# A change to a kernel

A Trainium2 kernel in Tile for eight cores. Each change is traced through the code before it is run; then its result is given, and at the end why.

## The inputs

From the reference program:

~~~python
D_MODEL = 1024
BATCH = 1
SEQ = 2048
DEPTH = 1
HEAD_DIM = 64
N_MIXERS = 4
GROUP_WIDTH = D_MODEL // N_MIXERS
GROUP_HEADS = GROUP_WIDTH // HEAD_DIM
CHUNK = 128
POOL_WINDOWS = (2, 4, 8, 16)
POOL_GROUPS = len(POOL_WINDOWS)
POOL_GROUP_DIM = GROUP_WIDTH // POOL_GROUPS
WINDOW = 128
SWA_Q_HEADS = GROUP_HEADS
SWA_KV_HEADS = 2
SWA_GROUP = SWA_Q_HEADS // SWA_KV_HEADS
SB_HEADS = GROUP_HEADS
SB_BLOCK = 128
N_BUCKETS = 32
MAX_DISTANCE = 128
D_FF = ((8 * D_MODEL // 3 + 255) // 256) * 256
EPS = 1e-6
IN_SIZES = (GROUP_WIDTH, GROUP_WIDTH, GROUP_WIDTH,
            GROUP_WIDTH, SWA_KV_HEADS * HEAD_DIM, SWA_KV_HEADS * HEAD_DIM,
            GROUP_WIDTH, GROUP_WIDTH, GROUP_WIDTH)
D_IN = sum(IN_SIZES)
kernel_name = "hybrid_parallel_headgroup_trunk"
_first_inputs = setup_float32
_narrow_inputs = setup_float32
~~~

The reference program's inputs, by name, type and shape, before any split over the cores:

~~~text
x: bfloat16 [1, 2048, 1024]
w_in: bfloat16 [1, 1024, 2048]
w_out: bfloat16 [1, 1024, 1024]
sgu_w: bfloat16 [1, 4, 128, 128]
sgu_b: bfloat16 [1, 4, 128]
pool_w: bfloat16 [1, 4, 64, 64]
pool_scale: bfloat16 [1, 256]
swa_sinks: bfloat16 [1, 4]
rel_bias: bfloat16 [32, 4]
mix_out_gain: bfloat16 [1, 1024]
norm_mix: bfloat16 [1, 1024]
norm_ffn: bfloat16 [1, 1024]
w_gate_up: bfloat16 [1, 1024, 5632]
w_down: bfloat16 [1, 2816, 1024]
norm_final: bfloat16 [1024]
~~~

## The kernel

This version passes the check below. Parts that the changes do not touch are left out, as marked.

~~~python
import math
import ml_dtypes
import numpy as np
from concourse import bass, mybir
from concourse.replica_groups import get_cc_xor_peer_info
BF = mybir.dt.bfloat16
F32 = mybir.dt.float32
F16 = mybir.dt.float16
AF = mybir.ActivationFunctionType
OP = mybir.AluOpType
AX = mybir.AxisListType
EPS = 1e-6
NEG = -1e30
WINS = (2, 4, 8, 16)
GROUPS = [list(range(8))]
def input_shard_spec():
    return {}
def _bucket(d):
    if d < 16:
        return d
    large = 16 + int(np.float32(np.log(np.float32(d) / np.float32(16.0))) / np.float32(math.log(8.0)) * np.float32(16))
    return min(large, 31)
def _tables():
    k = np.arange(128)
    ident = np.eye(128)
    anti = np.eye(128)[::-1]
    negu = -(k[:, None] >= k[None, :]).astype(np.float64)
    nego = -np.ones((128, 128))
    tril = (k[:, None] <= k[None, :]).astype(np.float64)
    c1 = np.concatenate([ident, anti, tril], axis=1)
    ch = np.concatenate([negu, nego], axis=1)
    wins = np.array([[WINS[2 * pr + p // 64] for p in range(128)] for pr in range(2)]).T[:, :, None]
    tok = np.arange(256)[None, None, :]
    c2 = []
    for c in range(8):
        i = np.arange(16)
        valid = k[:, None] < c + 8 * i[None, :]
        m = np.where(valid, 0.0, NEG)
        mm = np.tile(m, (1, 4))
        hz = np.full((128, 8), 0.0 if c == 0 else 1.0)
        inv = 1.0 / (np.minimum(tok + 1, wins) if c == 0 else wins + 0 * tok)
        neg = np.full((128, 8), NEG if c == 0 else 0.0)
        c2.append(np.concatenate([mm, hz, inv.reshape(128, 512), neg], axis=1))
    c2 = np.concatenate(c2, axis=0)
    oh = np.zeros((33, 384))
    for i in range(384):
        d = 255 - i
        if 0 <= d < 128:
            oh[_bucket(d), i] = 1.0
        else:
            oh[32, i] = NEG
    bf = ml_dtypes.bfloat16
    return c1.astype(bf), c2.astype(bf), oh.astype(bf), ch.astype(np.float16)
def kernel(tc, ins, outs):
    nc = tc.nc
    ds = bass.ds
    x = ins["x"][0]
    w_in = ins["w_in"][0].rearrange("(k p) n -> p k n", p=128)
# ... lines 59 to 62 left out
    c1d = nc.inline_tensor(c1n, name="tab1")
    c2d = nc.inline_tensor(c2n, name="tab2")
    ohd = nc.inline_tensor(ohn, name="tab3")
    chd = nc.inline_tensor(chn, name="tab4")
    pid = nc.partition_id()
    sb = tc.alloc_tile_pool(name="sb", bufs=1)
    ps = tc.alloc_tile_pool(name="ps", bufs=1, space=bass.MemoryType.PSUM)
    dr = tc.alloc_tile_pool(name="dr", bufs=1, space=bass.MemoryType.DRAM)
    V, A, GP, T, SY = nc.vector, nc.scalar, nc.gpsimd, nc.tensor, nc.sync
    cur = [0]
    def at(shape, dt, name, off=None, bufs=1):
        n = int(np.prod(shape[1:])) * (4 if dt == F32 else 2)
        n = (n + 63) // 64 * 64
        if off is None:
            off = cur[0]
            cur[0] += n * bufs
        def make():
            return sb.tile(list(shape), dt, name=name, tag=name, offset=off, bufs=bufs)
        return make() if bufs == 1 else make
    wo = at([128, 8, 1024], BF, "wo")
    xs = at([128, 2, 1024], BF, "xs")
    wk = at([128, 8, 256], BF, "wk", off=cur[0])
    wv = at([128, 8, 256], BF, "wv", off=cur[0] + 4096)
    x1 = at([128, 2, 1024], F32, "x1")
    ysend = at([128, 8, 6, 32], BF, "ysend")
    yrecv = at([128, 8, 6, 32], BF, "yrecv")
    yl = at([128, 6, 8, 32], BF, "yl")
    IDT = at([128, 128], BF, "IDT")
    C1 = at([128, 2 * 128], BF, "C1")
    CH = at([128, 256], F16, "CH")
    C2 = at([128, 520], BF, "C2")
    MK = at([128, 72], BF, "MK")
    gn = at([128, 32], F32, "gn")
    nfin = at([128, 1024], BF, "nfin")
    gffb = at([128, 1024], BF, "gffb")
    nhalf = at([128, 8], F32, "nhalf")
    junk = at([128, 1024], BF, "junk")
    jv = at([128, 256], BF, "jv")
    jk2 = at([128, 1024], BF, "jk2")
    small_off = cur[0]
    cur[0] += 64 * 56
    small_n = [0]
    def small(shape, name):
        o = small_off + 64 * small_n[0]
        small_n[0] += 1
        assert small_n[0] <= 56
        return sb.tile(list(shape), F32, name=name, tag=name, offset=o, bufs=1)
    ident = IDT[:]
    anti = C1[:, 0:128]
    tril = C1[:, 128:256]
    negU = CH[:, 0:128]
    negO = CH[:, 128:256]
    l0 = cur[0]
    xc = at([128, 3, 1024], BF, "xc")
    xhat = at([128, 1024], BF, "xhat", bufs=2)
    kmine = at([128, 512], BF, "kmine")
    vmine = at([128, 512], BF, "vmine")
    qmine = at([128, 8, 2, 32], BF, "qmine")
    qrecv = at([128, 8, 2, 32], BF, "qrecv")
# ... lines 122 to 125 left out
    Y = at([128, 2, 3, 256], F32, "Y")
    l1, cur[0] = cur[0], l0
    hT = at([128, 8, 256], BF, "hT")
    xh2 = at([128, 1024], BF, "xh2", bufs=2)
# ... lines 130 to 135 left out
    s0 = cur[0]
    kall = at([128, 8, 512], BF, "kall")
    vall = at([128, 8, 512], BF, "vall")
    steps = {0: list(range(7, -1, -1)), 1: list(range(15, -1, -1))}
    def lo_of(t, j):
        return max(16 * j - 128 * t, 0)
    spA = {(t, j): at([128, 4, 128 - lo_of(t, j)], F16, f"sp{t}_{j}") for t in (0, 1) for j in steps[t]}
    wz = [at([128, 4, 128], BF, f"wz{i}") for i in range(8)]
    qz = at([128, 4, 256], BF, "qz")
    Rb = at([128, 4, 128], F16, "Rb", bufs=5)
    s1 = cur[0]
    e0 = cur[0]
    wq = at([128, 8, 256], BF, "wq")
    wa = at([128, 8, 512], BF, "wa")
# ... lines 150 to 167 left out
    pw = at([128, 2, 128], BF, "pw")
    psc = at([128, 256], BF, "psc")
    Yn = at([128, 2, 3, 256], BF, "Yn")
    M2 = at([128, 4, 256], BF, "M2")
    M2b = at([128, 4, 256], BF, "M2b")
    G = at([128, 128], BF, "G")
    G2 = at([128, 128], BF, "G2")
    rb = at([128, 4], BF, "rb")
    oht = at([128, 384], BF, "oht")
    gsb = at([128, 384], BF, "gsb")
    snk = at([128, 4], BF, "snk")
    e1 = cur[0]
    LIM = 212800
    print("offs", s0, s1, e0, e1)
    assert e1 <= LIM, e1
    npre = (LIM - e0) // 8192
    post = [LIM // 64 * 64 - 8192 * (i + 1) for i in range((LIM - e1) // 8192)]
    places = post + [e0 + 8192 * i for i in range(npre - len(post))]
    places = places[:11]
    npre = len(places)
    later = [s0 + 22 * 2048 + 8192 * i for i in range((s1 - s0 - 22 * 2048) // 8192)]
    places += later[: 11 - len(places)]
    n10 = len(places)
    places += places[: 11 - len(places)]
    print("places", npre, n10, len(post))
    wg = [at([128, 8, 512], BF, f"wg{i}", off=places[i]) for i in range(11)]
    wd = at([128, 22, 1024], BF, "wd", off=s0)
    def mm(name, bank):
        return ps.tile([128, 512], F32, name=name, tag=f"{name}_{bank}", offset=2048 * bank, bufs=1)
    def tp(name, bank):
        return ps.tile([128, 8, 128], BF, name=name, tag=f"{name}_{bank}", offset=2048 * bank, bufs=1)
    xcv = x.rearrange("(b p) d -> b p d", p=128)
    xsv = x.rearrange("(i r) d -> r i d", r=8)
    def ld(dst, src):
        SY.dma_start(out=dst, in_=src)
    guard = tc.manual_schedule()
    guard.__enter__()
    warm = junk[:, 0:512]
    V.memset(warm, 0.0)
    V.memset(nhalf[:], -0.5)
    A.dma_start(out=IDT[:], in_=c1d[:, 0:128])
    for t in range(2):
        ld(xc[:, 1 + t, :], xcv[ds(2 * pid + t, 1)].rearrange("b p d -> p (b d)"))
    A.dma_start(out=G[0:8, :], in_=ins["norm_mix"][0].rearrange("(k p) -> k p", p=128))
    ld(wk[:], w_in[:, :, 1536:1792])
    ld(wq[:], w_in[:, :, 1280:1536])
    ld(xc[:, 0, :], xcv[ds((2 * pid + 15) % 16, 1)].rearrange("b p d -> p (b d)"))
    ld(MK[:], c2d[ds(pid * 128, 128), 0:72])
    ld(wa[:], w_in[:, :, 0:512])
    ld(wv[:], w_in[:, :, 1792:2048])
    A.activation(out=jk2[:, 0:8], in_=nhalf[:], func=AF.Gelu_apprx_tanh)
    GP.memset(rb[:], 1.0)
    GP.dma_start(out=rb[0:32, :], in_=ins["rel_bias"][:, :])
    GP.dma_start(out=oht[0:33, :], in_=ohd[:, :])
    GP.memset(pw[:], 0.0)
    for i in range(1, 8):
        GP.memset(wz[i][:, :, 0:16 * i], 0.0)
    GP.memset(vc[:, :, :, 64:65], 1.0)
    V.memset(qz[:], 0.0)
    V.memset(qcz[:], 0.0)
    ccx = tc.collective(replica_groups=GROUPS, shared_outs=[kall[:], qrecv[:], vall[:]], sems=3)
    cc = ccx.__enter__()
    pwarm = mm("pwarm", 5)
    for i in range(11):
        T.matmul(pwarm[:], lhsT=warm[:, 0:128], rhs=warm, start=True, stop=True)
    def rstd_of(ss, n, name):
        shp = list(ss.shape)
        r = small(shp, name)
        V.tensor_scalar(out=r[:], in0=ss, scalar1=1.0 / n, scalar2=EPS, op0=OP.mult, op1=OP.add)
        GP.tensor_tensor(out=r[:], in0=r[:], in1=nhalf[:, 0:shp[1]], op=OP.pow)
        return r
    gmix, gout, sgub = gn[:, 0:8], gn[:, 16:24], gn[:, 24:28]
    ssq = small([128, 3], "ssq")
    nrm = {}
    def norm_a(idx, src):
        sa = small([128, 2], f"sa{idx}")
        A.activation(out=jk2[:, 0:512], in_=src[:, 0:512], func=AF.Square, scale=1.0 / 32,
                     accum_out=sa[:, 0:1])
        V.scalar_tensor_tensor(out=junk[:, 512:1024], in0=src[:, 512:1024], scalar=1.0 / 1024, in1=src[:, 512:1024],
                               op0=OP.mult, op1=OP.mult, accum_out=sa[:, 1:2])
        r = small([128, 1], f"rin{idx}")
        V.tensor_scalar(out=r[:], in0=sa[:, 0:1], scalar1=sa[:, 1:2], scalar2=EPS, op0=OP.add, op1=OP.add)
        GP.tensor_tensor(out=r[:], in0=r[:], in1=nhalf[:, 0:1], op=OP.pow)
        nrm[idx] = r
    def norm_x(idx, src):
        xh = xhat()
        V.tensor_scalar(out=xh[:], in0=src, scalar1=nrm[idx][:, 0:1], scalar2=None, op0=OP.mult)
        nrm[idx] = xh
    def norm_t(idx, b0, b1):
        pa, pb = tp("xtp", b0), tp("xtp", b1)
        for k in range(8):
            T.transpose((pa if k < 5 else pb)[:, k, :], nrm[idx][:, k * 128:(k + 1) * 128], ident)
        nrm[idx] = pa, pb
    def norm_e(idx, dst, col):
        pa, pb = nrm[idx]
        for a, b in ((0, 3), (3, 5)):
            V.tensor_tensor(out=dst[:, a:b, col:col + 128], in0=pa[:, a:b, :],
                            in1=gmix[:, a:b].unsqueeze(2).broadcast_to([128, b - a, 128]), op=OP.mult)
        for k in range(5, 8):
            A.activation(out=dst[:, k, col:col + 128], in_=pb[:, k, :], func=AF.Copy, scale=gmix[:, k:k + 1])
# ... lines 268 to 271 left out
    V.tensor_copy(out=gn[:, 0:8], in_=gps[:, 0, 0:8])
# ... lines 273 to 277 left out
    norm_e(1, xTc, 256)
    pg = mm("pg", 5)
    T.matmul(pg[0:4, 0:384], lhsT=rb[0:33, :], rhs=oht[0:33, :], start=True, stop=True)
    norm_a(2, xc[:, 0, :])
    pks = [mm("pk", 3), mm("pk", 2)]
    for t in range(2):
        for m in range(2):
            for k in range(8):
                T.matmul(pks[m][:, t * 128:t * 128 + 128], lhsT=wk[:, k, m * 128:(m + 1) * 128],
                         rhs=xTc[:, k, 128 + 128 * t:256 + 128 * t], start=(k == 0), stop=(k == 7))
    A.copy(out=kmine[:, 0:256], in_=pks[0][:, 0:256])
    V.tensor_copy(out=kmine[:, 256:512], in_=pks[1][:, 0:256])
    V.tensor_copy(out=gsb[0:4, :], in_=pg[0:4, 0:384])
    for m in range(2):
        pq = mm("pq", 4 + m)
        for k in range(8):
            T.matmul(pq[:, 0:256], lhsT=wq[:, k, m * 128:(m + 1) * 128], rhs=xTc[:, k, 128:384],
                     start=(k == 0), stop=(k == 7))
        V.tensor_scalar(out=qmine[:, :, m, :], in0=pq[:, 0:256].rearrange("p (f s) -> p s f", s=8),
                        scalar1=0.125, scalar2=None, op0=OP.mult)
    norm_x(2, xc[:, 0, :])
    r0, r1, r2 = cc.sems
    i0 = cc.remote_dma_broadcast_einops(kall[:], kmine[:], remote_sem=r0, repeat="R p f -> S p R f")
    i1 = cc.remote_dma_broadcast_einops(
        qrecv[:].rearrange("p r c f -> p r (c f)"), qmine[:].rearrange("p s c f -> p s (c f)"), remote_sem=r1,
        rearrange="R p S f -> S p R f")
    GP.memset(wb[0:1, 0, 0:2], 0.0)
    cc.wait_inc(r0, i0, acquire=[kall[:]])
    cc.wait_inc(r1, i1, acquire=[qrecv[:]])
    for t in range(2):
        pu = mm("pu", 3 if t == 0 else 7)
        for k in range(8):
            T.matmul(pu[:], lhsT=xTc[:, k, 128 + 128 * t:256 + 128 * t], rhs=wa[:, k, :], start=(k == 0), stop=(k == 7))
        if t == 0:
            norm_t(2, 6, 1)
            norm_e(2, xTc, 0)
        A.activation(out=gu[:, t, :], in_=pu[:, 0:256], func=AF.Gelu_apprx_tanh)
        A.activation(out=gv[:, t].rearrange("p h d -> p (h d)"), in_=pu[:, 256:512], func=AF.Gelu_apprx_tanh)
    def v_proj(t):
        if t == 0:
            pvs.append(mm("pv", 6))
        pv = pvs[0]
        for k in range(8):
            T.matmul(pv[:, t * 256:t * 256 + 256], lhsT=xTc[:, k, 128 + 128 * t:256 + 128 * t], rhs=wv[:, k, :],
                     start=(k == 0), stop=(k == 7))
        V.tensor_copy(out=vmine[:, t * 256:t * 256 + 256], in_=pv[:, t * 256:t * 256 + 256])
    pvs = []
    def v_send():
        i2 = cc.remote_dma_broadcast_einops(vall[:], vmine[:], remote_sem=r2, repeat="R p f -> S p R f")
        GP.memset(wo[0:1, 0, 0:2], 0.0)
        cc.wait_inc(r2, i2, acquire=[vall[:]])
        ccx.__exit__(None, None, None)
        ld(wo[:], w_out)
        for t in range(2):
            ld(xs[:, t, :], xsv[ds(pid, 1), t * 128:(t + 1) * 128, :].rearrange("r i d -> i (r d)"))
        ld(gffb[:], ins["norm_ffn"][0].partition_broadcast(128))
        ld(nfin[:], ins["norm_final"][:].partition_broadcast(128))
        load_wg(0)
    gd = dr.tile([4, 384], BF, name="gd")
    ld(wb[:], w_in[:, :, 512:768])
    ld(wc[:], w_in[:, :, 768:1280])
    ld(gd[:], gsb[0:4, :])
    gap = gd[:]
    ld(C1[:], c1d[:, 128:384])
    ld(CH[:], chd[:, :])
    ld(G2[0:8, :], ins["mix_out_gain"][0].rearrange("(k p) -> k p", p=128))
    ld(G2[8:12, :], ins["sgu_b"][0])
    ld(swl[:], ins["sgu_w"][0].rearrange("h t s -> t h s"))
    ld(M2[:], bass.AP(gap.tensor, gap.offset, [[1, 128], [384, 4], [1, 256]]))
    ld(C2[:], c2d[ds(pid * 128, 128), 72:592])
    pwv = ins["pool_w"][0].rearrange("(pr gg) c d -> gg c pr d", gg=2)
    for g in range(2):
        ld(pw[64 * g:64 * g + 64, :, 64 * g:64 * g + 64], pwv[g])
    ld(psc[:], ins["pool_scale"][0].partition_broadcast(128))
    ld(snk[:], ins["swa_sinks"][0].partition_broadcast(128))
    def load_wg(p):
        ld(wg[p][:, :, 0:256], wgu[:, :, 256 * p:256 * p + 256])
        ld(wg[p][:, :, 256:512], wgu[:, :, 2816 + 256 * p:2816 + 256 * p + 256])
    held = {}
    def b_proj(pr):
        pp = mm("pp", 3 + pr)
        for k in range(8):
            T.matmul(pp[:, 0:272], lhsT=wb[:, k, pr * 128:pr * 128 + 128], rhs=xTc[:, k, 112:384],
                     start=(k == 0), stop=(k == 7))
        held["p", pr] = pp
    def b_ev(pr):
        A.copy(out=pT_[:, pr, :], in_=held["p", pr][:, 0:272])
    def b_pool():
        def add(out, a, b):
            GP.tensor_tensor(out=out, in0=a, in1=b, op=OP.add)
        GP.tensor_tensor(out=pT_[:, :, 0:16], in0=pT_[:, :, 0:16],
                         in1=MK[:, 64:65].unsqueeze(2).broadcast_to([128, 2, 16]), op=OP.mult)
        add(p2_[:, 1, 1:272], pT_[:, 1, 1:272], pT_[:, 1, 0:271])
        add(p4_[:, 3:272], p2_[:, 1, 3:272], p2_[:, 1, 1:270])
# ... lines 372 to 376 left out
        add(pf_[64:128, 0, :], p2_[64:128, 0, 16:272], p2_[64:128, 0, 14:270])
        GP.tensor_tensor(out=pf_[:], in0=pf_[:], in1=C2[:, 0:512].rearrange("p (a b) -> p a b", a=2), op=OP.mult)
        GP.tensor_tensor(out=ybT[:], in0=pf_[:], in1=pT_[:, :, 16:272], op=OP.subtract)
    def c_perm():
        wcv = wc[:, :, 0:256].rearrange("p k (kv g d) -> p k kv g d", kv=2, g=2)
        for g in range(2):
            V.tensor_copy(out=wcq[:, :, g, :].rearrange("p k (kv d) -> p k kv d", kv=2), in_=wcv[:, :, :, g, :])
    def c_projk():
        pkc = mm("pkc", 6)
        for k in range(8):
            T.matmul(pkc[:, 0:384], lhsT=wc[:, k, 256:384], rhs=xTc[:, k, :], start=(k == 0), stop=(k == 7))
        V.tensor_copy(out=kT[:], in_=pkc[:, 0:384])
    pvcs = []
    def c_projv(t):
        if t == 0:
            pvcs.append(mm("pvc", 5))
        pvc = pvcs[0]
        for k in range(8):
            T.matmul(pvc[:, t * 128:(t + 1) * 128], lhsT=xTc[:, k, 128 * t:128 * t + 128], rhs=wc[:, k, 384:512],
                     start=(k == 0), stop=(k == 7))
        if t == 2:
            V.tensor_copy(out=vc[:, :, :, 0:64], in_=pvc[:, 0:384].rearrange("p (t k d) -> p t k d", t=3, k=2))
    def c_projq(g):
        pqc = mm("pqc", 4 if g == 0 else 7)
        for k in range(8):
            T.matmul(pqc[:, 0:256], lhsT=wcq[:, k, g, :], rhs=xTc[:, k, 128:384], start=(k == 0), stop=(k == 7))
        held["q", g] = pqc
    def c_evq(g):
        pqc = held["q", g]
        for kv in range(2):
            r = 64 * kv
            if g == 0:
                V.tensor_scalar(out=qcz[r:r + 64, 2 * kv + g, :], in0=pqc[r:r + 64, 0:256], scalar1=0.125,
                                scalar2=None, op0=OP.mult)
            else:
                A.activation(out=qcz[r:r + 64, 2 * kv + g, :], in_=pqc[r:r + 64, 0:256], func=AF.Copy, scale=0.125)
    def a_norm():
        gv3 = gv[:].rearrange("p t h d -> p (t h) d")
        gs3 = gvs[:].rearrange("p t h d -> p (t h) d")
        mu = small([128, 8], "mu")
        V.tensor_reduce(out=mu[:], in_=gv3, axis=AX.X, op=OP.add)
        V.tensor_scalar(out=mu[:], in0=mu[:], scalar1=1.0 / 64, scalar2=None, op0=OP.mult)
        V.tensor_tensor(out=gv3, in0=gv3, in1=mu[:].unsqueeze(2).broadcast_to([128, 8, 64]), op=OP.subtract)
        V.tensor_tensor(out=gs3, in0=gv3, in1=gv3, op=OP.mult)
        var = small([128, 8], "var")
        V.tensor_reduce(out=var[:], in_=gs3, axis=AX.X, op=OP.add)
        arv.append(rstd_of(var[:], 64, "rv"))
    arv = []
    def a_scale():
        V.tensor_tensor(out=vn[:].rearrange("p t h d -> p (t h) d"), in0=gv[:].rearrange("p t h d -> p (t h) d"),
                        in1=arv[0][:].unsqueeze(2).broadcast_to([128, 8, 64]), op=OP.mult)
    def a_prep():
        pw_ = tp("swt", 1)
        T.transpose(pw_[:, 4, 0:12], G2[0:12, :], ident[0:12, 0:12])
        for h in range(4):
            T.transpose(pw_[:, h, :], swl[:, h, :], ident)
        V.tensor_copy(out=gn[:, 16:28], in_=pw_[:, 4, 0:12])
        V.tensor_tensor(out=wT[:], in0=pw_[:, 0:4, :], in1=tril.unsqueeze(1).broadcast_to([128, 4, 128]), op=OP.mult)
    def a_mix():
        pm = mm("pm", 1)
        for h in range(4):
            T.matmul(pm[:, h * 128:(h + 1) * 128], lhsT=wT[:, h, :], rhs=vn[:, :, h, :], start=(h == 0),
                     stop=(h == 3), skip_group_check=True)
        V.tensor_tensor(out=mixb[:].rearrange("p h t d -> p h (t d)"), in0=pm[:].rearrange("p (h n) -> p h n", h=4),
                        in1=sgub.unsqueeze(2).broadcast_to([128, 4, 128]), op=OP.add)
        for t in range(2):
            GP.tensor_tensor(out=Y[:, t, 0, :].rearrange("p (h d) -> p h d", h=4), in0=mixb[:, :, t, :],
                             in1=gu[:, t, :].rearrange("p (h d) -> p h d", h=4), op=OP.mult)
    def b_out():
        pyb = mm("pyb", 5)
        for t in range(2):
            for pr in range(2):
                T.matmul(pyb[:, t * 256 + pr * 128:t * 256 + pr * 128 + 128], lhsT=ybT[:, pr, t * 128:t * 128 + 128], rhs=pw[:, pr, :],
                         start=(t == 0 and pr == 0), stop=(t == 1 and pr == 1), skip_group_check=True)
        V.tensor_tensor(out=Y[:, :, 1, :], in0=pyb[:].rearrange("p (t n) -> p t n", t=2),
                        in1=psc[:].unsqueeze(1).broadcast_to([128, 2, 256]), op=OP.mult)
    snf = small([128, 4], "snf")
    negc = small([128, 1], "negc")
    def c_bias2():
        V.tensor_copy(out=negc[:], in_=C2[:, 512:513])
        V.tensor_scalar(out=M2b[:, :, 0:128], in0=M2[:, :, 0:128], scalar1=negc[:, 0:1], scalar2=None, op0=OP.add)
        V.tensor_copy(out=M2b[:, :, 128:256], in_=M2[:, :, 128:256])
        V.tensor_copy(out=snf[:], in_=snk[:])
    mxs, dens, pls, sds = {}, {}, {}, {}
    def c_logits(t):
        M = M2b if t == 0 else M2
        mx = small([128, 4], f"mx{t}")
        mxs[t] = mx
        for b in range(2):
            pl = mm("pl", (3 if t == 0 else 6) + b)
            pls[t, b] = pl
            for h in range(2):
                T.matmul(pl[:, h * 256:(h + 1) * 256], lhsT=qcz[:, 2 * b + h, t * 128:(t + 1) * 128],
                         rhs=kT[:, t * 128:t * 128 + 256], start=(h == 0), stop=False, skip_group_check=True)
            T.matmul(pl[:], lhsT=anti, rhs=M[:, 2 * b:2 * b + 2, :], start=False, stop=True, skip_group_check=True)
    def c_max(t):
        mx = mxs[t]
        for b in range(2):
            V.tensor_reduce(out=mx[:, 2 * b:2 * b + 2], in_=pls[t, b][:].rearrange("p (h k) -> p h k", h=2), axis=AX.X,
                            op=OP.max)
        V.tensor_tensor(out=mx[:], in0=mx[:], in1=snf[:], op=OP.max)
        sd = small([128, 4], f"sd{t}")
        sds[t] = sd
        V.tensor_tensor(out=sd[:], in0=snf[:], in1=mx[:], op=OP.subtract)
        V.tensor_scalar(out=mx[:], in0=mx[:], scalar1=-1.0, scalar2=None, op0=OP.mult)
    def c_exp(t, h):
        mx, sd = mxs[t], sds[t]
        A.activation(out=Pps[t][:, h, :], in_=pls[t, h // 2][:, (h % 2) * 256:(h % 2) * 256 + 256], func=AF.Exp,
                     bias=mx[:, h:h + 1])
        if h == 3:
            A.activation(out=sd[:], in_=sd[:], func=AF.Exp)
    def c_tr(t):
        b0 = 3 if t == 0 else 6
        ptp = [tp("ptp", b0), tp("ptp", b0 + 1)]
        for h in range(4):
            for b in range(2):
                T.transpose(ptp[h // 2][:, 2 * h + b, :], Pps[t][:, h, b * 128:(b + 1) * 128], ident)
        V.tensor_copy(out=PTs[t][:, 0:4, :], in_=ptp[0][:, 0:4, :])
        V.tensor_copy(out=PTs[t][:, 4:8, :], in_=ptp[1][:, 4:8, :])
    def c_pv(t):
        po = mm("po", 3 if t == 0 else 6)
        for h in range(4):
            for b in range(2):
                T.matmul(po[:, h * 65:(h + 1) * 65], lhsT=PTs[t][:, 2 * h + b, :],
                         rhs=vc[:, t + b, h // 2, :], start=(b == 0), stop=(b == 1))
        sd = sds[t]
        den = small([128, 4], f"den{t}")
        po3 = po[:, 0:260].rearrange("p (h d) -> p h d", h=4)
        V.tensor_tensor(out=den[:], in0=po3[:, :, 64], in1=sd[:], op=OP.add)
        V.reciprocal(out=den[:], in_=den[:])
        V.tensor_tensor(out=Y[:, t, 2, :].rearrange("p (h d) -> p h d", h=4),
                        in0=po3[:, :, 0:64],
                        in1=den[:].unsqueeze(2).broadcast_to([128, 4, 64]), op=OP.mult)
    ssy = small([128, 6], "ssy")
    yst = {}
    def y_sq(t, g):
        c = 2 * g + t
        if g < 2:
            A.activation(out=jk2[:, 0:256], in_=Y[:, t, g, :], func=AF.Square, accum_out=ssy[:, c:c + 1])
        else:
            V.scalar_tensor_tensor(out=jv[:], in0=Y[:, t, g, :], scalar=1.0, in1=Y[:, t, g, :], op0=OP.mult,
                                   op1=OP.mult, accum_out=ssy[:, c:c + 1])
    def y_rs(g0, g1):
        yst[g0] = rstd_of(ssy[:, 2 * g0:2 * g1], 256, f"ry{g0}")
    def y_scale(g0, *gs):
        for g in gs:
            r = yst[g0][:, 2 * (g - g0):2 * (g - g0) + 2]
            (GP if g == 0 else V).tensor_tensor(out=Yn[:, :, g, :], in0=Y[:, :, g, :], in1=r.unsqueeze(2).broadcast_to([128, 2, 256]),
                            op=OP.mult)
    def y_tr(g0, g1, b0, b1):
        n = 2 * (g1 - g0)
        ps_ = [tp("pyt", b0), tp("pyt", b1)]
        for t in range(2):
            for c in range(n):
                T.transpose(ps_[t][:, c, :], Yn[:, t, g0 + c // 2, (c % 2) * 128:(c % 2) * 128 + 128], ident)
        V.tensor_tensor(
            out=ysend[:, :, 2 * g0:2 * g1, 0:16].rearrange("p s c m -> p c s m"),
            in0=ps_[0][:, 0:n, :].rearrange("p c (m s) -> p c s m", s=8),
            in1=gout[:, 2 * g0:2 * g1].unsqueeze(2).unsqueeze(3).broadcast_to([128, n, 8, 16]), op=OP.mult)
        for c in range(n):
            A.activation(out=ysend[:, :, 2 * g0 + c, 16:32], in_=ps_[1][:, c, :].rearrange("p (m s) -> p s m", s=8),
                         func=AF.Copy, scale=gout[:, 2 * g0 + c:2 * g0 + c + 1])
    def y_send():
        with tc.collective(replica_groups=GROUPS, shared_outs=[yrecv[:]], sems=1) as cc:
            (rs,) = cc.sems
            inc = cc.remote_dma_broadcast_einops(
                yrecv[:].rearrange("p r c f -> p r (c f)"), ysend[:].rearrange("p s c f -> p s (c f)"), remote_sem=rs,
                rearrange="R p S f -> S p R f")
            cc.wait_inc(rs, inc, acquire=[yrecv[:]])
        for p in range(2, npre):
            GP.memset(wg[p][0:1, 0, 0:2], 0.0)
        for p in range(2, npre):
            load_wg(p)
    ylv = yl[:].rearrange("p c r f -> p c (r f)")
    def y_unpack():
        V.tensor_copy(out=yl[:], in_=yrecv[:].rearrange("p r c f -> p c r f"))
    pxs = {}
    def x_mm(t, n):
        px = mm("px", 3 + n)
        for c in range(6):
            T.matmul(px[:], lhsT=ylv[:, c, 128 * t:128 * t + 128], rhs=wo[:, c, n * 512:(n + 1) * 512],
                     start=(c == 0), stop=(c == 5))
        pxs[t, n] = px
    def x_add(t, n):
        V.tensor_tensor(out=x1[:, t, n * 512:(n + 1) * 512], in0=pxs[t, n][:], in1=xs[:, t, n * 512:(n + 1) * 512],
                        op=OP.add)
    def x_pre(t, n):
        x_mm(t, n)
        x_add(t, n)
    def kt(j, m):
        return kall[:, j // 2, m * 256 + (j % 2) * 128:m * 256 + (j % 2) * 128 + 128]
    def vt(j, h):
        o = (j % 2) * 256 + h * 64
        return vall[:, j // 2, o:o + 64]
    seq = [(0, j) for j in steps[0]] + [(1, j) for j in steps[1]]
    zs = {}
    def z_into(z4, t, j, last):
        lo = lo_of(t, j)
        diag = j >= 8 * t
        for m in range(2):
            T.matmul(z4[:, 2 * m:2 * m + 2, lo:128], lhsT=kt(j, m),
                     rhs=qz[:, 2 * m:2 * m + 2, 128 * t + lo:128 * t + 128],
                     start=(m == 0), stop=(last and m == 1 and not diag), skip_group_check=True)
        if diag:
            T.matmul(z4[:, :, lo:lo + 16], lhsT=ident, rhs=MK[:, 0:64], start=False, stop=last, skip_group_check=True)
    def z_mm(i):
        pz = mm("pz", (0, 1, 2, 5)[i % 4] if i < 12 else i % 3)
        z4 = pz[:].rearrange("p (h n) -> p h n", h=4)
        z_into(z4, *seq1[i], True)
        zs[i] = z4
    def z_act(i):
        t, j = seq1[i]
        lo = lo_of(t, j)
        A.activation(out=spA[t, j][:], in_=zs[i][:, :, lo:128], func=AF.Softplus)
    seq1 = [(0, 7), (1, 15), (0, 6), (1, 14), (0, 5), (1, 13), (0, 4), (1, 12), (0, 3), (1, 11), (0, 2), (1, 0), (1, 1),
            (0, 1), (1, 2), (1, 3), (1, 4), (1, 10), (1, 5), (0, 0), (1, 6), (1, 9), (1, 7), (1, 8)]
    assert sorted(seq1) == sorted(seq)
    for h in range(4):
        m, r = h // 2, 64 * (h % 2)
        V.tensor_copy(out=qz[r:r + 64, h, :].rearrange("p (r f) -> p r f", r=8), in_=qrecv[r:r + 64, :, m, :])
    for nz in range(3):
        z_mm(nz)
    nz = 3
    v_proj(0)
    v_proj(1)
    a_norm()
    v_send()
    Rs, ws, pws = {}, {}, {}
    def rr(i):
        t, j = seq[i]
        if j == steps[t][0]:
            return
        tp_, jp = seq[i - 1]
        lo, top = lo_of(t, jp), steps[t][0]
        sp = spA[t, jp]
        Rn = Rb()
        if jp == top:
            V.tensor_copy(out=Rn[:, :, lo:128], in_=sp[:])
        else:
            l2 = lo_of(t, jp + 1)
            if l2 > lo:
                V.tensor_copy(out=Rn[:, :, lo:l2], in_=sp[:, :, 0:l2 - lo])
            V.tensor_tensor(out=Rn[:, :, l2:128], in0=Rs[i - 1][:, :, l2:128], in1=sp[:, :, l2 - lo:], op=OP.add)
        Rs[i] = Rn
    fill1 = {
        3: [lambda: b_proj(0)], 5: [lambda: b_proj(1), c_perm], 6: [lambda: b_ev(0)], 7: [c_projk],
        8: [lambda: b_ev(1), b_pool], 9: [lambda: c_projq(0), lambda: c_evq(0)],
        11: [lambda: c_projq(1), c_bias2], 13: [lambda: c_evq(1)],
        14: [lambda: c_logits(0), lambda: c_max(0)], 16: [lambda: c_logits(1), lambda: c_max(1), a_scale],
        20: [lambda: rr(0), lambda: rr(1), lambda: rr(2), lambda: rr(3)],
        23: [lambda: c_projv(0), lambda: c_projv(1), lambda: c_projv(2), a_prep],
    }
    for i in range(len(seq1)):
        while nz < len(seq1) and nz <= i + (3 if nz < 12 else 2):
            z_mm(nz)
            nz += 1
        z_act(i)
        for f in fill1.get(i, []):
            f()
    load_wg(1)
    pacc = mm("pacc", 2)
    def w_mm(i):
        t, j = seq[i]
        lo, top = lo_of(t, j), steps[t][0]
        pz = mm("pw", (2, 0, 5, 0, 1, 0, 1)[i] if i < 7 else (0, 1, 5)[(i - 7) % 3])
        z4 = pz[:].rearrange("p (h n) -> p h n", h=4)
        z_into(z4, t, j, False)
        T.matmul(z4[:, :, lo:128], lhsT=negU, rhs=spA[t, j][:], start=False, stop=(j == top), skip_group_check=True)
        if j < top:
            l2 = lo_of(t, j + 1)
            T.matmul(z4[:, :, l2:128], lhsT=negO, rhs=Rs[i][:, :, l2:128], start=False, stop=True,
                     skip_group_check=True)
        pws[i] = z4
    def w_act(i):
        t, j = seq[i]
        lo = lo_of(t, j)
        w = wz[j % 8]
        A.activation(out=w[:, :, lo:128], in_=pws[i][:, :, lo:128], func=AF.Exp)
        ws[i] = w
    def w_pv(i):
        t, j = seq[i]
        for h in range(4):
            T.matmul(pacc[:, t * 256 + h * 64:t * 256 + h * 64 + 64], lhsT=ws[i][:, h, :], rhs=vt(j, h),
                     start=(i == 0 and h == 0), stop=(j == 0), skip_group_check=True)
    ss1 = small([128, 8], "ss1")
    fst = {}
    def fin_y(t):
        fst["yd"] = yd()
        A.copy(out=fst["yd"][:], in_=pacc[:, t * 256:t * 256 + 256])
    def fin_q(t):
        A.activation(out=jk2[:, 0:256], in_=pacc[:, t * 256:t * 256 + 256], func=AF.Square, accum_out=ss1[:, t:t + 1])
    def fin_a(t):
        ydt = fst["yd"]
        pt2 = tp("pt2", 6)
        for c in range(2):
            T.transpose(pt2[:, c, :], ydt[:, c * 128:(c + 1) * 128], ident)
        ydT_ = ydT()
        V.tensor_tensor(out=ydT_[:], in0=pt2[:, 0:2, :], in1=gout[:, 6:8].unsqueeze(2).broadcast_to([128, 2, 128]),
                        op=OP.mult)
        fst[t] = (rstd_of(ss1[:, t:t + 1], 256, f"ryd{t}"), ydT_)
    def fin_b(t):
        r, ydT_ = fst[t]
        for n in range(2):
            px = mm("px2", 3 + n)
            for c in range(2):
                T.matmul(px[:], lhsT=ydT_[:, c, :], rhs=wo[:, 6 + c, n * 512:(n + 1) * 512], start=(c == 0),
                         stop=(c == 1))
            xv = x1[:, t, n * 512:(n + 1) * 512]
            V.scalar_tensor_tensor(out=xv, in0=px[:], scalar=r[:, 0:1], in1=xv, op0=OP.mult, op1=OP.add)
            if n == 0:
                A.activation(out=junk[:, 0:512], in_=xv, func=AF.Square, scale=1.0 / 32,
                             accum_out=ss1[:, 2 + 2 * t:3 + 2 * t])
            else:
                V.scalar_tensor_tensor(out=junk[:, 512:1024], in0=xv, scalar=1.0 / 1024, in1=xv, op0=OP.mult,
                                       op1=OP.mult, accum_out=ss1[:, 3 + 2 * t:4 + 2 * t])
        r = small([128, 1], f"rf{t}")
        V.tensor_scalar(out=r[:], in0=ss1[:, 2 + 2 * t:3 + 2 * t], scalar1=ss1[:, 3 + 2 * t:4 + 2 * t], scalar2=EPS,
                        op0=OP.add, op1=OP.add)
        GP.tensor_tensor(out=r[:], in0=r[:], in1=nhalf[:, 0:1], op=OP.pow)
        fst[t] = r
    def fin_c(t):
        r = fst[t]
        xh = xh2()
        for n in range(2):
            V.scalar_tensor_tensor(out=xh[:, n * 512:(n + 1) * 512], in0=x1[:, t, n * 512:(n + 1) * 512],
                                   scalar=r[:, 0:1], in1=gffb[:, n * 512:(n + 1) * 512], op0=OP.mult, op1=OP.mult)
        fst[t] = xh
    def fin_d(t):
        xh = fst[t]
        pa, pb = tp("htp", 7), tp("htp", 6)
        for k in range(8):
            T.transpose((pa if k < 4 else pb)[:, k, :], xh[:, k * 128:(k + 1) * 128], ident)
        A.copy(out=hT[:, 0:4, t * 128:(t + 1) * 128], in_=pa[:, 0:4, :])
        V.tensor_copy(out=hT[:, 4:8, t * 128:(t + 1) * 128], in_=pb[:, 4:8, :])
    pre2 = {}
    fill2 = {
        0: [lambda: c_exp(0, 0)], 1: [lambda: c_exp(0, 1), lambda: c_exp(0, 2), a_mix],
        2: [lambda: c_exp(0, 3), lambda: c_exp(1, 0)], 3: [lambda: c_tr(0), lambda: c_exp(1, 1), lambda: c_exp(1, 2)],
        4: [b_out, lambda: c_exp(1, 3), lambda: y_sq(0, 0)],
        5: [lambda: c_pv(0), lambda: y_sq(1, 0)],
        6: [lambda: c_tr(1), lambda: y_sq(0, 1), lambda: y_sq(1, 1), lambda: y_rs(0, 2)],
        7: [lambda: y_sq(0, 2)], 8: [lambda: c_pv(1), lambda: y_scale(0, 0), lambda: y_sq(1, 2), lambda: y_rs(2, 3)], 9: [lambda: y_scale(0, 1)],
        11: [lambda: y_scale(2, 2)], 12: [ lambda: fin_y(0)],
        13: [lambda: y_tr(0, 2, 4, 3)], 14: [lambda: y_tr(2, 3, 7, 6), y_send],
        16: [lambda: fin_q(0)], 17: [lambda: fin_a(0)], 18: [y_unpack], 19: [lambda: x_pre(0, 0), lambda: x_pre(0, 1)],
        20: [lambda: fin_b(0)], 21: [lambda: fin_c(0)], 23: [lambda: x_mm(1, 0), lambda: x_add(1, 0)],
    }
    for i in range(len(seq)):
        if i + 4 < len(seq):
            rr(i + 4)
        w_mm(i)
        if i >= 2:
            w_pv(i - 2)
        w_act(i)
        for f in fill2.get(i, []):
            f()
    fin_d(0)
    w_pv(len(seq) - 2)
    w_pv(len(seq) - 1)
    fin_y(1)
    fin_q(1)
    A.activation(out=jk2[:, 0:8], in_=nhalf[:], func=AF.Silu)
    x_mm(1, 1)
    x_add(1, 1)
    for p in range(npre, n10):
        load_wg(p)
    for p in range(2):
        ld(wd[:, 11 * p:11 * p + 11, :], wdn[:, 11 * p:11 * p + 11, :])
    def gate_up(f, pf, c0, c1):
        for s in range(2):
            for k in range(8):
                o = s * 256 + (f % 2) * 128
                T.matmul(pf[:, s * 256 + c0:s * 256 + c1], lhsT=wg[f // 2][:, k, o:o + 128], rhs=hT[:, k, c0:c1],
                         start=(k == 0), stop=(k == 7))
    def act_mul(f, pf, c0=0, c1=256):
        sl = silu()
        A.activation(out=sl[:, c0:c1], in_=pf[:, c0:c1], func=AF.Silu)
        V.tensor_tensor(out=hff[:, f, c0:c1], in0=sl[:, c0:c1], in1=pf[:, 256 + c0:256 + c1], op=OP.mult)
    F0 = 6
    pairs = []
    def pair_new(f, c0, bank):
        pf = mm("pf", bank)
        pairs.append((f, c0, pf[:].rearrange("p (c s n) -> p c s n", c=2, s=2)))
    def pair_mm(c):
        f, c0, p4 = pairs[-1]
        for si in range(2):
            for k in range(8):
                o = si * 256 + c * 128
                T.matmul(p4[:, c, si, :], lhsT=wg[f // 2][:, k, o:o + 128], rhs=hT[:, k, c0:c0 + 128],
                         start=(k == 0), stop=(k == 7))
    def pair_act():
        f, c0, p4 = pairs.pop(0)
        sl = silu()
        slv = sl[:].rearrange("p (c n) -> p c n", c=2)
        A.activation(out=slv, in_=p4[:, :, 0, :], func=AF.Silu)
        V.tensor_tensor(out=hff[:, f:f + 2, c0:c0 + 128], in0=slv, in1=p4[:, :, 1, :], op=OP.mult)
# ... lines 773 to 828 left out
        o1 = t * 128 + p1
# ... lines 830 to 842 left out
        V.tensor_tensor(out=ssf[:, 2:3], in0=ssf[:, 0:1], in1=ssf[:, 1:2], op=OP.add)
# ... lines 844 to 904 left out
~~~

## The check

Each version is built for the chip and then run in the instruction-level simulator with its race detector on. The run must end, and the outputs must be finite and agree with the reference within bounds. A version can fail by a data race, a semaphore race, a deadlock, NaN or inf, wrong values, a read of memory that it has not written, or a refusal by the build. The simulator fills memory that was never written with NaN and refuses most reads of bytes that still belong to an earlier tile. Tile gives a tile its slot at its first write; tiles of one tag take their slots in the order in which the code first writes them, while other ready work may be reordered; a deadlock over slots is found when the kernel is built. The race detector takes semaphore waits and drains, with what follows from them, as order. Queue order serves between TensorE's matmuls and transposes, except in the row-tile case below; on another engine it does not order a compute instruction's write after an earlier compute instruction's read, whatever the distance. It also counts as data races, when nothing orders them, two engines on one PSUM bank and 32-partition quadrant, reads included; two matmuls from different row tiles of one tiling mode into one bank and quadrant; and two Pool instructions in which different Q7 cores both read or both write the same 16 partitions, the cores being counted from each operand's start partition. A wait on an engine's compute instruction covers its earlier compute instructions. Most reads of SBUF or PSUM bytes last written under another tensor's name are refused, padding included.

## Change 1, to the kernel above

~~~diff
--- before.py
+++ after.py
@@ -40,7 +40,13 @@
         hz = np.full((128, 8), 0.0 if c == 0 else 1.0)
         inv = 1.0 / (np.minimum(tok + 1, wins) if c == 0 else wins + 0 * tok)
         neg = np.full((128, 8), NEG if c == 0 else 0.0)
-        c2.append(np.concatenate([mm, hz, inv.reshape(128, 512), neg], axis=1))
+        sel = np.zeros((128, 16))
+        for r in range(128):
+            g, half = r % 16, r % 64
+            for q in range(16):
+                j = 2 * (q // 4) + q % 2
+                sel[r, q] = 1.0 if half < 32 and (g == 0 or j < g <= 8) else 0.0
+        c2.append(np.concatenate([mm, hz, sel, inv.reshape(128, 512), neg], axis=1))
     c2 = np.concatenate(c2, axis=0)
     oh = np.zeros((33, 384))
     for i in range(384):
@@ -91,7 +97,7 @@
     C1 = at([128, 2 * 128], BF, "C1")
     CH = at([128, 256], F16, "CH")
     C2 = at([128, 520], BF, "C2")
-    MK = at([128, 72], BF, "MK")
+    MK = at([128, 88], BF, "MK")
     gn = at([128, 32], F32, "gn")
     nfin = at([128, 1024], BF, "nfin")
     gffb = at([128, 1024], BF, "gffb")
@@ -177,6 +183,9 @@
     gsb = at([128, 384], BF, "gsb")
     snk = at([128, 4], BF, "snk")
     e1 = cur[0]
+    qx = at([128, 4, 128], BF, "qx", off=l0 + 6144)
+    CS = at([128, 2, 128], BF, "CS", off=l0 + 7168)
+    kx = [at([128, 4, 512], BF, "kxe", off=e0 + 65536), at([128, 4, 512], BF, "kxo", off=l0)]
     LIM = 212800
     print("offs", s0, s1, e0, e1)
     assert e1 <= LIM, e1
@@ -212,7 +221,7 @@
     ld(wk[:], w_in[:, :, 1536:1792])
     ld(wq[:], w_in[:, :, 1280:1536])
     ld(xc[:, 0, :], xcv[ds((2 * pid + 15) % 16, 1)].rearrange("b p d -> p (b d)"))
-    ld(MK[:], c2d[ds(pid * 128, 128), 0:72])
+    ld(MK[:], c2d[ds(pid * 128, 128), 0:88])
     ld(wa[:], w_in[:, :, 0:512])
     ld(wv[:], w_in[:, :, 1792:2048])
     A.activation(out=jk2[:, 0:8], in_=nhalf[:], func=AF.Gelu_apprx_tanh)
@@ -320,8 +329,15 @@
         for k in range(8):
             T.matmul(pv[:, t * 256:t * 256 + 256], lhsT=xTc[:, k, 128 + 128 * t:256 + 128 * t], rhs=wv[:, k, :],
                      start=(k == 0), stop=(k == 7))
-        V.tensor_copy(out=vmine[:, t * 256:t * 256 + 256], in_=pv[:, t * 256:t * 256 + 256])
+        if t == 1:
+            V.tensor_copy(out=vmine[:], in_=pv[:])
     pvs = []
+    def cs_sel():
+        GP.memset(CS[:], 0.0)
+        for e in range(2):
+            r = 64 - 64 * e
+            GP.tensor_copy(out=kx[e][r:r + 64].rearrange("p r (a n) -> p (r a) n", n=128),
+                           in_=MK[r:r + 64, 72:88].unsqueeze(2).broadcast_to([64, 16, 128]))
     def v_send():
         i2 = cc.remote_dma_broadcast_einops(vall[:], vmine[:], remote_sem=r2, repeat="R p f -> S p R f")
         GP.memset(wo[0:1, 0, 0:2], 0.0)
@@ -344,7 +360,7 @@
     ld(G2[8:12, :], ins["sgu_b"][0])
     ld(swl[:], ins["sgu_w"][0].rearrange("h t s -> t h s"))
     ld(M2[:], bass.AP(gap.tensor, gap.offset, [[1, 128], [384, 4], [1, 256]]))
-    ld(C2[:], c2d[ds(pid * 128, 128), 72:592])
+    ld(C2[:], c2d[ds(pid * 128, 128), 88:608])
     pwv = ins["pool_w"][0].rearrange("(pr gg) c d -> gg c pr d", gg=2)
     for g in range(2):
         ld(pw[64 * g:64 * g + 64, :, 64 * g:64 * g + 64], pwv[g])
@@ -495,6 +511,7 @@
         V.tensor_copy(out=PTs[t][:, 4:8, :], in_=ptp[1][:, 4:8, :])
     def c_pv(t):
         po = mm("po", 3 if t == 0 else 6)
+        held["po"] = po
         for h in range(4):
             for b in range(2):
                 T.matmul(po[:, h * 65:(h + 1) * 65], lhsT=PTs[t][:, 2 * h + b, :],
@@ -525,16 +542,18 @@
                             op=OP.mult)
     def y_tr(g0, g1, b0, b1):
         n = 2 * (g1 - g0)
-        ps_ = [tp("pyt", b0), tp("pyt", b1)]
+        ps_ = [tp("pyt", b0)]
+        ps_.append(tp("pyt", b1) if b1 != b0 else ps_[0])
+        o1 = n if b1 == b0 else 0
         for t in range(2):
             for c in range(n):
-                T.transpose(ps_[t][:, c, :], Yn[:, t, g0 + c // 2, (c % 2) * 128:(c % 2) * 128 + 128], ident)
+                T.transpose(ps_[t][:, t * o1 + c, :], Yn[:, t, g0 + c // 2, (c % 2) * 128:(c % 2) * 128 + 128], ident)
         V.tensor_tensor(
             out=ysend[:, :, 2 * g0:2 * g1, 0:16].rearrange("p s c m -> p c s m"),
             in0=ps_[0][:, 0:n, :].rearrange("p c (m s) -> p c s m", s=8),
             in1=gout[:, 2 * g0:2 * g1].unsqueeze(2).unsqueeze(3).broadcast_to([128, n, 8, 16]), op=OP.mult)
         for c in range(n):
-            A.activation(out=ysend[:, :, 2 * g0 + c, 16:32], in_=ps_[1][:, c, :].rearrange("p (m s) -> p s m", s=8),
+            A.activation(out=ysend[:, :, 2 * g0 + c, 16:32], in_=ps_[1][:, o1 + c, :].rearrange("p (m s) -> p s m", s=8),
                          func=AF.Copy, scale=gout[:, 2 * g0 + c:2 * g0 + c + 1])
     def y_send():
         with tc.collective(replica_groups=GROUPS, shared_outs=[yrecv[:]], sems=1) as cc:
@@ -597,6 +616,7 @@
     for nz in range(3):
         z_mm(nz)
     nz = 3
+    cs_sel()
     v_proj(0)
     v_proj(1)
     a_norm()
@@ -618,9 +638,55 @@
                 V.tensor_copy(out=Rn[:, :, lo:l2], in_=sp[:, :, 0:l2 - lo])
             V.tensor_tensor(out=Rn[:, :, l2:128], in0=Rs[i - 1][:, :, l2:128], in1=sp[:, :, l2 - lo:], op=OP.add)
         Rs[i] = Rn
+    NS = 16
+    CS5 = CS[:].rearrange("p m (e c) -> p m e c", e=2)
+    pcs = {}
+    def cs_keys(e):
+        V.tensor_copy(out=kx[e][64 * e:64 * e + 64], in_=kall[64 * e:64 * e + 64, 0:4, :])
+    def cs_q():
+        for e in range(2):
+            r = 64 * e
+            GP.tensor_copy(out=qx[r:r + 64].rearrange("p (m e) n -> p m e n", e=2)[:, :, e, :],
+                          in_=qz[r:r + 64, :, 128:256].rearrange("p (m e) n -> p m e n", e=2)[:, :, e, :])
+    def cs_mm(view, g, src):
+        for h in range(4):
+            T.matmul(view[:, h // 2, 1 - h % 2, g:g + 1], lhsT=src[:, h, :], rhs=negO[:, 0:1], start=True, stop=True,
+                     skip_group_check=True)
+    def cs_ev(view, g0, g1):
+        V.tensor_copy(out=CS5[:, :, :, g0:g1], in_=view[:, :, :, g0:g1])
+        V.tensor_tensor(out=CS5[:, :, :, 16 + g0:16 + g1], in0=view[:, :, :, g0:g1], in1=CS5[:, :, :, g0:g1],
+                        op=OP.subtract)
+    def cs_view(p):
+        return p.rearrange("p (m e g) -> p m e g", m=2, e=2)
+    def cs_early():
+        view = cs_view(pvcs[0][:, 384:448])
+        for g in range(1, 5):
+            cs_mm(view, g, spA[1, g])
+        cs_ev(view, 1, 5)
+    def cs_mid(g):
+        if g == 5:
+            pcs[0] = held["po"][:, 384:448]
+        cs_mm(cs_view(pcs[0]), g, spA[1, g])
+        if g == 8:
+            cs_ev(cs_view(pcs[0]), 5, 9)
+    def cs_last():
+        view = cs_view(mm("pcs", 7)[:, 0:64])
+        cs_mm(view, 0, Rs[NS - 1])
+        cs_ev(view, 0, 1)
+    def cs_tr():
+        pt = tp("pct", 7)
+        for m in range(2):
+            T.transpose(pt[:, m, :], CS[:, m, :], ident)
+        for e in range(2):
+            r = 64 - 64 * e
+            out = qx[r:r + 64].rearrange("p (m e) n -> p m e n", e=2)[:, :, e, :]
+            if e:
+                A.copy(out=out, in_=pt[r:r + 64, 0:2, :])
+            else:
+                V.tensor_copy(out=out, in_=pt[r:r + 64, 0:2, :])
     fill1 = {
-        3: [lambda: b_proj(0)], 5: [lambda: b_proj(1), c_perm], 6: [lambda: b_ev(0)], 7: [c_projk],
-        8: [lambda: b_ev(1), b_pool], 9: [lambda: c_projq(0), lambda: c_evq(0)],
+        3: [lambda: b_proj(0)], 5: [lambda: b_proj(1), c_perm], 6: [lambda: b_ev(0), lambda: cs_keys(0)], 7: [c_projk, lambda: cs_keys(1)],
+        8: [lambda: b_ev(1), b_pool, cs_q], 9: [lambda: c_projq(0), lambda: c_evq(0)],
         11: [lambda: c_projq(1), c_bias2], 13: [lambda: c_evq(1)],
         14: [lambda: c_logits(0), lambda: c_max(0)], 16: [lambda: c_logits(1), lambda: c_max(1), a_scale],
         20: [lambda: rr(0), lambda: rr(1), lambda: rr(2), lambda: rr(3)],
@@ -640,6 +706,14 @@
         lo, top = lo_of(t, j), steps[t][0]
         pz = mm("pw", (2, 0, 5, 0, 1, 0, 1)[i] if i < 7 else (0, 1, 5)[(i - 7) % 3])
         z4 = pz[:].rearrange("p (h n) -> p h n", h=4)
+        if i >= NS:
+            T.matmul(z4[:], lhsT=negU, rhs=spA[t, j][:], start=True, stop=False, skip_group_check=True)
+            for h in range(4):
+                o = (h // 2) * 256 + (j % 2) * 128
+                T.matmul(z4[:, h, :], lhsT=kx[h % 2][:, j // 2, o:o + 128], rhs=qx[:, h, :], start=False,
+                         stop=(h == 3), skip_group_check=True)
+            pws[i] = z4
+            return
         z_into(z4, t, j, False)
         T.matmul(z4[:, :, lo:128], lhsT=negU, rhs=spA[t, j][:], start=False, stop=(j == top), skip_group_check=True)
         if j < top:
@@ -677,7 +751,7 @@
     def fin_b(t):
         r, ydT_ = fst[t]
         for n in range(2):
-            px = mm("px2", 3 + n)
+            px = mm("px2", 7 - n)
             for c in range(2):
                 T.matmul(px[:], lhsT=ydT_[:, c, :], rhs=wo[:, 6 + c, n * 512:(n + 1) * 512], start=(c == 0),
                          stop=(c == 1))
@@ -710,19 +784,19 @@
         V.tensor_copy(out=hT[:, 4:8, t * 128:(t + 1) * 128], in_=pb[:, 4:8, :])
     pre2 = {}
     fill2 = {
-        0: [lambda: c_exp(0, 0)], 1: [lambda: c_exp(0, 1), lambda: c_exp(0, 2), a_mix],
+        0: [lambda: c_exp(0, 0), cs_early], 1: [lambda: c_exp(0, 1), lambda: c_exp(0, 2), a_mix],
         2: [lambda: c_exp(0, 3), lambda: c_exp(1, 0)], 3: [lambda: c_tr(0), lambda: c_exp(1, 1), lambda: c_exp(1, 2)],
         4: [b_out, lambda: c_exp(1, 3), lambda: y_sq(0, 0)],
-        5: [lambda: c_pv(0), lambda: y_sq(1, 0)],
+        5: [lambda: c_pv(0), lambda: y_sq(1, 0), lambda: cs_mid(5), lambda: cs_mid(6), lambda: cs_mid(7), lambda: cs_mid(8)],
         6: [lambda: c_tr(1), lambda: y_sq(0, 1), lambda: y_sq(1, 1), lambda: y_rs(0, 2)],
         7: [lambda: y_sq(0, 2)], 8: [lambda: c_pv(1), lambda: y_scale(0, 0), lambda: y_sq(1, 2), lambda: y_rs(2, 3)], 9: [lambda: y_scale(0, 1)],
-        11: [lambda: y_scale(2, 2)], 12: [ lambda: fin_y(0)],
-        13: [lambda: y_tr(0, 2, 4, 3)], 14: [lambda: y_tr(2, 3, 7, 6), y_send],
-        16: [lambda: fin_q(0)], 17: [lambda: fin_a(0)], 18: [y_unpack], 19: [lambda: x_pre(0, 0), lambda: x_pre(0, 1)],
-        20: [lambda: fin_b(0)], 21: [lambda: fin_c(0)], 23: [lambda: x_mm(1, 0), lambda: x_add(1, 0)],
+        11: [lambda: y_scale(2, 2)], 10: [lambda: fin_y(0)], 12: [cs_last],
+        13: [cs_tr, lambda: y_tr(0, 2, 4, 3)], 14: [lambda: y_tr(2, 3, 6, 6), y_send],
+        16: [lambda: fin_q(0)], 17: [lambda: fin_a(0)], 18: [y_unpack], 19: [lambda: x_pre(0, 0), lambda: x_pre(0, 1), lambda: fin_b(0)],
+        21: [lambda: fin_c(0)], 23: [lambda: x_mm(1, 0), lambda: x_add(1, 0)],
     }
     for i in range(len(seq)):
-        if i + 4 < len(seq):
+        if i + 4 < NS:
             rr(i + 4)
         w_mm(i)
         if i >= 2:
~~~

### Trace

1. The hunks in order.
- `_tables`: `sel` (128 x 16) goes into `c2`, whose row becomes 64+8+16+512+8 = 608 columns.
- `MK`: width 72 becomes 88, and its load takes columns 0:88.
- New tiles: `qx` at l0+6144, `CS` at l0+7168, `kx[0]` at e0+65536, `kx[1]` at l0.
- `v_proj`: one copy of `pv` at t=1 instead of two.
- `cs_sel`: Pool writes to `CS` and to one half of each `kx`.
- `C2` load: columns 88:608.
- `c_pv` saves `po`; `y_tr` may put both halves in one bank.
- The `cs_*` functions: column sums on TensorE into banks 5, 3 and 7, then a transpose into `qx`.
- `w_mm`: for `i >= NS` (16) a new form with `kx` and `qx`; `rr` now stops at 15.
- `fin_b`: banks 3+n become 7-n. `fill2`: new places for the calls.

2. Table widths. `MK` at 72 columns is 144 bytes and at 88 is 176; both round to 192, so no offset moves. `c2d[..., 88:608]` is 520 columns, as `C2` holds, with 512 of `inv` and then `neg`. `MK[:, 72:88]` is `sel`. These agree.

3. Do the l0 tiles collide with live ones? `xc` takes l0 to l0+6144 and `xhat` the next 4096. `kx[1]` ends at l0+4096, `qx` ends at l0+7168 and `CS` at l0+7680. The last printed use of `xc` is `norm_x(2, ...)`, and of `xhat` is `norm_t(2, 6, 1)`, both before `cs_sel()`. Later, `hT` takes l0 to l0+4096, first written in `fin_d(0)` after the loop, when `w_mm(23)` has been issued. The first `xh2` buffer, at i=21, takes l0+4096 to l0+6144, between `kx[1]` and `qx`. The uses come in program order, so the slots can be released in turn.

4. Does `kx[0]` at e0+65536 meet an e-phase tile or a `wg` place? The declarations of lines 150 to 167 are left out, so e1 cannot be formed. The printed tail after them is 10368 bytes, and 65536 is eight `wg` places. The position fits a gap between the low and the high places, but this stays open and no fault is claimed.

5. `v_proj`. `pv` is one bank, 512 columns. t=0 fills 0:256 and t=1 fills 256:512 before `V.tensor_copy(out=vmine[:], in_=pv[:])`. `v_send` comes after both. Nothing is read early.

6. Does `sel` index the right column? For `kx`, q = r*4 + a, with r = j//2 and a = 2m + j%2; then `2 * (q // 4) + q % 2` is j. In `w_mm`, `o = (h // 2) * 256 + (j % 2) * 128` picks the same a. Rows g=0 and j<g<=8 are chosen; row g carries block g's sum and row 0 the base. The even head has keys in partitions 0 to 63 and sums in 64 to 127: `kx[0]` gets `sel` at r=64, and `view[:, h // 2, 1 - h % 2, g:g + 1]` puts even heads at e=1. Rows 16 to 31 hold the rounding remainder. The algebra matches the old `negO` term.

7. `cs_early` at i=0. The source `spA[1, g]` for g=1..4 has lo = 0, so all 128 columns exist. The target is columns 384:448 of `pvc`, and the evacuated columns 1:5 of each (m, e) are each written. Each product is a single `start=True` matmul: it clears bits in the bank, not data, as the Trainium skill's page on PSUM states, so the finished `pvc` columns survive.

8. `cs_mid` at i=5 uses `po[:, 384:448]`, bank 3, with g=5..8. `lo_of(1, 8)` is 16*8-128 = 0, so `spA[1, 8]` is also full width. Columns 5:9 are evacuated and written.

9. `cs_last` at i=12: `cs_mm(view, 0, Rs[NS - 1])` passes `Rs[15]`, and `cs_mm` takes `lhsT=src[:, h, :]`, all 128 columns. Which columns did `rr(15)` write? `seq[15]` is (1, 8), and `tp_, jp = seq[i - 1]` gives (1, 9). `lo = lo_of(1, 9)` = 144-128 = 16. The top is 15, so the else branch runs: `l2 = lo_of(1, 10)` = 32. The copy writes `Rn[:, :, 16:32]` and the add writes `Rn[:, :, 32:128]`. Nothing writes `Rn[:, :, 0:16]`.

10. Could another line fill those columns? `Rn = Rb()` is a fresh tile, and the diff adds no memset to `rr`. The old reader took `Rs[i][:, :, l2:128]` with `l2 = lo_of(1, 9)` = 16, which avoided the gap. The new reader does not.

11. Could the slot hold usable old bytes? `Rb` has 5 slots. The tiles are made for i=1..7 (indices 0 to 6) and i=9..15 (7 to 13). `Rs[15]` is index 13, slot 3 if slots go in rotation. Earlier owners would be index 8, `Rs[10]` (writes from `lo_of(1, 14)` = 96), and index 3, `Rs[4]` (writes from `lo_of(0, 4)` = 64). Neither writes columns 0:16. The s-region, as printed, has no earlier overlay, so these bytes have never been written. In another slot they would be another tile's bytes, equally not `Rs[15]`'s.

12. What follows from the read? Four matmuls load 16 unwritten columns as stationary data. With NaN fill, sums for query tokens 0 to 15 are NaN, and through `cs_ev` and `cs_tr` they would reach `qx`, then every `w_mm(i >= 16)`. The read itself comes first.

13. Remaining places, briefly. `cs_tr` uses bank 7 after `cs_last` has evacuated it, and its two readers take different quadrants. `y_tr(2, 3, 6, 6)` has n=2, so slots 0:2 and 2:4 of one tile are disjoint. `fin_b` uses banks 7 and 6 after `y_tr` and `fin_a`; those reads precede it in program order and Tile supplies the waits. `cs_q` writes the key halves of `qx`, `cs_tr` the others, so `qx` is complete. `kx` rows are complete after `cs_keys` and `cs_sel`. `cs_sel`'s Pool writes share no bytes; their Q7 cores, counted from each operand's start partition, are not traced here.

14. Weighing. Step 9 is certain on every schedule, since it follows from constants and not from timing. The unseen e-phase layout of step 4 is only a possibility. The forecast is a refused read of the unwritten columns 0:16 of `Rs[15]`; the same fault could instead be reported as NaN if the simulator only sees its effect.

Verdict before the run: it reads memory that it has not written, or goes out of bounds (chance of passing: 4 in 100).

### Result

The version read memory that it had not written, or went out of bounds.

~~~text
concourse.bass_interp.WorkerFailure: Worker process crashed during simulation: 2 (exit code 1), 3 (exit code 1), 4 (exit code 1), 5 (exit code 1), 6 (exit code 1), 8 (exit code 1)
Worker 2 raised RuntimeError: Attempt to read data for sbuf tensor Rb_1019 (id: 160) accessed memory that's partially uninitialized
(The other workers' errors are in this exception's `raised`, and on stderr.)
~~~

## Trying a fix

Step 9 found this: the message's `Rb_1019` is an `Rb` tile, partially uninitialized, as `Rs[15]` is in columns 0:16. Blocks 9 to 15 contribute nothing there, so zeros are needed. `rr(15)` can supply them without changing the running sums; steps 7 and 8 clear the other sources.

~~~diff
--- before.py
+++ after.py
@@ -631,4 +631,6 @@
         sp = spA[t, jp]
         Rn = Rb()
+        if i == NS - 1:
+            V.memset(Rn[:, :, 0:lo], 0.0)
         if jp == top:
             V.tensor_copy(out=Rn[:, :, lo:128], in_=sp[:])
~~~

With `lo` equal to 16, the memset fills exactly the columns that the copy and the add leave out, so `cs_last` reads a complete tile. `NS` is assigned before `rr(15)` is called. The slot count and space are unchanged. The first fault may have hidden another one in the later `qx` and `kx` matmuls, in the overlays of left-out tiles or in precision. That is the main risk, and it is moderate. Chance of passing: 80 in 100.

The patched version passed the check.

The run confirms that zeroing `Rn[:, :, 0:lo]` for `NS - 1` removes the refused read, and that the feared second fault does not show; the patched version was not run on a chip. The patch cures the fault, since the running sum there is truly zero, and gives up nothing of the change, at the price of one Vector write. The same memset could stand in `cs_last`, before its `cs_mm`.

## Why change 1 failed

Memory must be written before it is read; the rule comes from the check and from the message. Before the change, `w_mm(15)` read `Rs[i][:, :, l2:128]` from the first written column on, and `rr(16)` filled the columns below it from `spA[1, 8]`.

By the code a chip would be harmed too (not run): leftover bytes would enter the base sum, so the exponents of 16 query columns in every `w_mm(i)` from 16 on could be wrong.

The trace in hindsight. Steps 9 and 10 decided it, and they hold.

Step 11 is false in "In another slot they would be another tile's bytes". The lowest `lo` among all the `Rb` writes is 16, in `Rs[7]` from (0, 1) and `Rs[15]` from (1, 9), so no `Rb` tile writes columns 0:16 in any of the 5 slots.

The message settles step 14's doubt whether NaN would be reported instead: the read was refused. Step 4 rested on left-out lines; the patched version keeps `off=e0 + 65536`, so that placement is no fault under this check.

To carry over. When a new reader takes a whole tile that earlier readers took only from a computed start column, work out from the writers' bounds which columns of that particular tile were filled, and what value the rest should hold.
